# A change to a kernel

A Trainium2 kernel in Tile. Each change is traced through the code before it is run; then its result is given, and at the end why.

## The inputs

From the reference program:

~~~python
D_MODEL = 1024
BATCH = 1
SEQ = 1024
DEPTH = 1
SSD_HEADS = 16
SSD_HEAD_DIM = 64
SSD_WIDTH = SSD_HEADS * SSD_HEAD_DIM
SSD_GROUPS = 2
SSD_STATE = 128
CONV_WIDTH = 4
CHUNK = 128
CONV_CH = SSD_WIDTH + 2 * SSD_GROUPS * SSD_STATE
ATT_HEADS = 16
ATT_HEAD_DIM = 64
ATT_WIDTH = ATT_HEADS * ATT_HEAD_DIM
Q_BLOCK = 128
MIX_WIDTH = SSD_WIDTH + ATT_WIDTH
IN_SIZES = (SSD_WIDTH, CONV_CH, SSD_HEADS, ATT_WIDTH, ATT_WIDTH, ATT_WIDTH, ATT_HEADS)
IN_WIDTH = sum(IN_SIZES)
D_FF = 4 * D_MODEL
EPS = 1e-5
kernel_name = "hymba_ssd_fox_sqrelu_block"
_first_inputs = setup_inputs
_narrow_inputs = setup_inputs
~~~

The reference program's inputs, by name, type and shape:

~~~text
x: float32 [1, 1024, 1024]
norm_mix_w: float32 [1, 1024]
w_in: float32 [1, 1024, 5664]
conv_w: float32 [1, 4, 1536]
conv_b: float32 [1, 1536]
dt_bias: float32 [1, 16]
a_log: float32 [1, 16]
d_skip: float32 [1, 16]
ssd_norm_w: float32 [1, 1024]
f_bias: float32 [1, 16]
w_out: float32 [1, 2048, 1024]
norm_mlp_w: float32 [1, 1024]
w_up: float32 [1, 1024, 4096]
w_down: float32 [1, 4096, 1024]
norm_final_w: float32 [1024]
~~~

## The kernel

This version passes the check below. Parts that the changes do not touch are left out, as marked.

~~~python
from collections import deque
from contextlib import ExitStack
import concourse.bass as bass
import concourse.tile as tile
from concourse import mybir
from concourse._compat import with_exitstack
from concourse.masks import make_identity
F32 = mybir.dt.float32
F32R = mybir.dt.float32r
BF16 = mybir.dt.bfloat16
AF = mybir.ActivationFunctionType
ALU = mybir.AluOpType
AX = mybir.AxisListType
P = 128
T = 1024
D = 1024
NK = D // P
NT = T // P
SSD_W = 1024
NH = 16
HD = 64
GW = 512
GH = 8
COL_Z = 0
COL_X = 1024
COL_B = 2048
COL_C = 2304
COL_DT = 2560
COL_Q = 2576
COL_K = 3600
COL_V = 4624
COL_F = 5648
FF = 4096
NF = FF // P
EPS = 1e-5
NEG = -1e30
FLOOR = -3e38
STAG = 5
VLAG = 4
# ... lines 40 to 59 left out
):
# ... lines 61 to 64 left out
    wup = w_up[0]
    wdown = w_down[0]
    yout = out[0]
    kept = set()
    class Ordered:
        def __init__(self, engine, key):
            self.engine, self.key = engine, key
        def __getattr__(self, op):
            call = getattr(self.engine, op)
            def run(*args, **kw):
                i = call(*args, **kw)
                if self.key in kept:
                    tc.keep_in_program_order(i)
                return i
            return run
    ve, ac, gp, te, sy = (
        Ordered(e, k)
        for e, k in ((nc.vector, "v"), (nc.scalar, "a"), (nc.gpsimd, "g"), (nc.tensor, "t"), (nc.sync, "s"))
    )
    cp = ctx.enter_context(tc.tile_pool(name="cp", bufs=1))
    mp = ctx.enter_context(tc.tile_pool(name="mp", bufs=1))
    sp = ctx.enter_context(tc.tile_pool(name="sp", bufs=2))
    dp = ctx.enter_context(tc.tile_pool(name="dp", bufs=1, space=bass.MemoryType.DRAM))
    pp = ctx.enter_context(tc.tile_pool(name="pp", bufs=1, space=bass.MemoryType.PSUM))
    BUFS = {"hT": 16, "ws": 2, "w": 6, "q": 12, "v": 4, "p": 4, "p0": 4, "t": 6, "y": 2, "vt": 1}
    PBUFS = {"d": 2, "s": 3, "t": 2, "v": 1}
    def sb(tag, shape, dt, name):
        return mp.tile(shape, dt, name=name, tag=tag, bufs=BUFS[tag])
    def small(shape, tag, name, bufs=4):
        return sp.tile(shape, F32, name=name, tag=tag, bufs=bufs)
    def ps(tag, name):
        return pp.tile([P, 512], F32, name=name, tag=tag, bufs=PBUFS[tag])
    def r32(ap):
        return ap.bitcast(F32)
    xts = []
    def xload(tt):
        xt = sb("q", [P, D], F32, f"x{tt}")
        sy.dma_start(out=xt, in_=xin[tt * P:(tt + 1) * P, :])
        xts.append(xt)
# ... lines 104 to 106 left out
    sy.dma_start(out=mraw, in_=norm_mix_w.rearrange("o (c p) -> (o c) p", p=P))
    ident = cp.tile([P, P], F32, name="ident")
# ... lines 109 to 116 left out
    causal = cp.tile([P, 512], BF16, name="causal")
    ve.memset(causal[:, 0:384], 0.0)
    ve.tensor_copy(causal[:, 384:512], maskf)
    warm = cp.tile([P, 1], F32, name="warm")
    ve.memset(warm, 0.0)
    ac.activation(warm, warm, AF.Exp)
    prm = cp.tile([P, 84], F32, name="prm")
# ... lines 124 to 126 left out
    def conv_wt(j, ct):
        return prm[:, j * 12 + ct:j * 12 + ct + 1]
    def conv_bs(ct):
        return prm[:, 48 + ct:49 + ct]
    def mixw(k):
        return prm[:, 76 + k:77 + k]
    def ssdw(k):
        return prm[:, 60 + k:61 + k]
    def mlpw(k):
        return prm[:, 68 + k:69 + k]
    mhalf = cp.tile([P, 1], F32, name="mhalf")
    ve.memset(mhalf, -0.5)
    def rstd_of(ss, n, name, eps=EPS):
        v = small([P, 1], "rs_v", f"v_{name}")
        gp.tensor_scalar(out=v, in0=ss, scalar1=1.0 / n, scalar2=eps, op0=ALU.mult, op1=ALU.add)
        gp.tensor_tensor(out=v, in0=v, in1=mhalf, op=ALU.pow)
        return v
    def wload(src, name):
        ws = sb("ws", [P, NK, P], F32, f"ws_{name}")
        if not isinstance(src, (list, tuple)):
            src = [(src, 0, P)]
        for s, a, b in src:
            sy.dma_start(out=ws[:, :, a:b], in_=s)
        return ws
    def wsplit(ws, name, th="w", tl="w"):
        wh = sb(th, list(ws.shape), F32R, f"wh_{name}")
        wl = sb(tl, list(ws.shape), F32R, f"wl_{name}")
        m = ws.shape[1] // 2
        for ix in ((slice(None), slice(0, m)), (slice(None), slice(m, 2 * m))):
            gp.tensor_scalar(out=wh[ix], in0=ws[ix], scalar1=1.0, scalar2=1.0, op0=ALU.mult, op1=ALU.mult)
            ve.tensor_tensor(out=wl[ix], in0=ws[ix], in1=r32(wh[ix]), op=ALU.subtract)
        return wh, wl
    def wcols(w, c0, n=P):
        return w[:, c0:c0 + n].rearrange("(k p) c -> p k c", p=P)
    def norm_transpose(src_tiles, wt, hh, hl, th, name):
        for k in range(NK):
            pt = ps(("s", "t")[k % 2], f"nt_{name}_{th}_{k}")
            for ti in range(4):
                te.transpose(
                    pt[:, ti * P:(ti + 1) * P], src_tiles[ti][:, k * P:(k + 1) * P], ident
                )
            dh = hh[k][:, th * 512:(th + 1) * 512]
            dl = hl[k][:, th * 512:(th + 1) * 512]
            ac.activation(dh, pt, AF.Copy, scale=wt(k))
            ve.scalar_tensor_tensor(
                out=dl, in0=pt, scalar=wt(k), in1=r32(dh), op0=ALU.mult, op1=ALU.subtract
            )
    hh = [sb("hT", [P, T], F32R, f"hh{k}") for k in range(NK)]
    hl = [sb("hT", [P, T], F32R, f"hl{k}") for k in range(NK)]
    junk = sb("p", [P, D], F32, "xsq")
    def xscale(tt, by):
        xt = xts[tt]
        ss = small([P, 1], "ss1", f"ss_x{tt}")
        ac.activation(junk, xt, AF.Square, accum_out=ss)
        rs = rstd_of(ss, D, f"x{tt}")
        by.tensor_scalar(out=xt, in0=xt, scalar1=rs, scalar2=1.0, op0=ALU.mult, op1=ALU.mult)
    def xturn(pr, k2):
        pt = ps(("s", "t")[k2 % 2], f"nt_x_{pr}_{k2}")
        for kk in range(2):
# ... lines 186 to 189 left out
        parts = []
        for kk in range(2):
# ... lines 192 to 196 left out
        for k, src, dh in parts:
# ... lines 198 to 201 left out
    v_t = sb("p0", [P, NT, 32], F32, "g_v")
    def gates():
        g3 = [P, NT, 32]
        def row(ap):
            return ap.unsqueeze(1).to_broadcast(g3)
        e_t = sb("p0", g3, F32, "g_e")
        ve.scalar_tensor_tensor(out=e_t, in0=v_t, scalar=-1.0, in1=v_t, op0=ALU.mult, op1=ALU.max)
        ac.activation(e_t, e_t, AF.Exp, scale=-1.0)
        s_t = sb("p0", g3, F32, "g_s")
        ve.tensor_scalar_add(s_t, e_t, 2.0)
        ve.reciprocal(s_t, s_t)
        ve.tensor_tensor(out=s_t, in0=s_t, in1=e_t, op=ALU.mult)
        s2_t = sb("p0", g3, F32, "g_s2")
        ve.tensor_tensor(out=s2_t, in0=s_t, in1=s_t, op=ALU.mult)
# ... lines 216 to 221 left out
        ve.scalar_tensor_tensor(out=l_t, in0=l_t, scalar=2.0, in1=s_t, op0=ALU.add, op1=ALU.mult)
        ve.scalar_tensor_tensor(out=s_t, in0=v_t, scalar=0.0, in1=l_t, op0=ALU.max, op1=ALU.add)
# ... lines 224 to 227 left out
        ve.tensor_tensor(out=v_t, in0=s_t, in1=row(hdec), op=ALU.mult)
        sp_t = cp.tile([P, NT, NH], F32, name="g_sp")
        ve.tensor_copy(sp_t, s_t[:, :, 0:NH])
        a_t = sb("q", [32, T], F32, "g_a")
        for hf in range(2):
# ... lines 233 to 237 left out
    yT_d = dp.tile([2 * SSD_W, T], F32, name="yT_d")
    def mm(out, lhsT, rhs, start=True, stop=True):
        te.matmul(out, lhsT, rhs, start=start, stop=stop)
    def tr(out, in_, idn):
        te.transpose(out, in_, idn)
# ... lines 243 to 248 left out
    def push(prep, body):
        queue.append([list(prep) if prep else [], body])
    def after(n, fn):
        later.append([tick[0] + n, fn])
    def run_later(until):
        due = sorted((x for x in later if x[0] <= until), key=lambda x: x[0])
        later[:] = [x for x in later if x[0] > until]
        for _, fn in due:
            fn()
    def ahead():
        for job in list(queue)[:look[0]]:
            if job[0]:
                job[0].pop(0)()
                return
# ... lines 263 to 281 left out
    def drain():
        fill(1 << 30)
    def proj_mm(wh, wl, name, done):
        for th in range(2):
            pd = ps("d", f"pj_{name}_{th}")
            n = 0
            for k in range(NK):
                for a, b in ((wh, hh), (wh, hl), (wl, hh)):
                    mm(pd, a[:, k, :], b[k][:, th * 512:(th + 1) * 512], n == 0, n == 3 * NK - 1)
                    n += 1
                    if n < 3 * NK:
                        yield
            done(th, pd)
            yield
    low = [ve]
    def split_pieces(load, name, w, tag="w", tail=None):
        st = {}
        def first():
            st["s"] = load()
        def half(hf):
            src = st["s"]
            n = src.shape[-1]
# ... lines 304 to 324 left out
        return [first, lambda: half(0), lambda: half(1)]
    def prep_cols(src, name, w):
        return split_pieces(lambda: wload(src, name), name, w)
    def xbc_job(ct, name, res):
        w = []
        def body():
            raw = sb("p", [P, T], F32, f"raw_{name}")
            def done(th, pd):
                ac.copy(raw[:, th * 512:(th + 1) * 512], pd)
            yield from proj_mm(*w, name, done)
# ... lines 335 to 338 left out
            def tap(s):
                ve.scalar_tensor_tensor(
                    out=acc[:, s:], in0=raw[:, :T - s], scalar=conv_wt(3 - s, ct), in1=acc[:, s:],
                    op0=ALU.mult, op1=ALU.add,
                )
            def last():
                o = sb("q", [P, T], F32, f"xbc_{name}")
                ac.activation(raw, acc, AF.Tanh)
                ve.scalar_tensor_tensor(out=o, in0=raw, scalar=1.0, in1=acc, op0=ALU.add, op1=ALU.mult)
                res[name[:-1] if name[0] != "x" else name[2:]] = o
# ... lines 349 to 379 left out
    def xbc_jobs(g):
        res = {}
        xbc_job(8 + g, f"b{g}", res)
        xbc_job(10 + g, f"c{g}", res)
        xbc_job(4 * g, f"x{g}0", res)
        bc_job(g, res)
        for i in range(1, 4):
            xbc_job(4 * g + i, f"x{g}{i}", res)
        return res
    gw = sb("t", [P, NK, 32], F32, "gw")
    def z_weights(g, cb, nm0, w, gate=False):
        prep = []
        nk = 3 if gate else 4
        c0 = COL_Z + g * GW + cb * 256
        for k0 in range(0, NK, nk):
            m = min(nk, NK - k0)
            nm = f"z{g}_{cb}_{nm0}_{k0}"
            rows = win[k0 * P:(k0 + m) * P]
            def load(rows=rows, nm=nm, m=m):
                ws = sb("p" if gate else "ws", [P, m, 256], F32, f"ws{nm}")
                sy.dma_start(out=ws, in_=wcols(rows, c0, 256))
                return ws
            prep += split_pieces(load, nm, w, "q" if gate and k0 else "w", gw[:, k0:k0 + m, :] if gate else None)
        return prep
    def z_job(g, cb, tts, z, w=None, gate=False):
        prep = None
        nk = 3 if gate else 4
# ... lines 407 to 434 left out
        push(prep, body)
    def hb3(ap):
        return ap.unsqueeze(2).to_broadcast([P, GH, HD])
    def ssd_scan(g, res, z, nfill, pre):
# ... lines 439 to 446 left out
            def heads(i0, i1):
                for h in range(i0, i1):
                    cs = tq["cum"][:, c, h0 + h:h0 + h + 1]
                    ac.activation(e[:, h, :], e[:, h, :], AF.Relu, scale=-1.0, bias=cs)
            def expo():
                ac.activation(e, e, AF.Exp, scale=-1.0)
            def times():
                ve.tensor_tensor(
                    out=e, in0=e, in1=cbm[:, c, :].unsqueeze(1).to_broadcast([P, GH, P]), op=ALU.mult
                )
# ... lines 457 to 478 left out
        def put(c):
            yf = py_in.pop(c)
            py = ps("v", f"py{g}_{c}")
            for i in range(4):
                tr(py[:, i * P:(i + 1) * P], yf[:, i * P:(i + 1) * P], ident)
            yt = sb("p0", [P, 4, P], F32, f"yt{g}_{c}")
            ac.copy(yt.rearrange("p i t -> p (i t)"), py)
            sy.dma_start(
                out=yT_d[g * GW:(g + 1) * GW, c * P:(c + 1) * P].rearrange("(i p) t -> p i t", p=P), in_=yt
            )
# ... lines 489 to 519 left out
                t2 = sb("p0", [P, GH, HD], F32, f"yo{nm}")
# ... lines 521 to 531 left out
            yf = sb("p0", [P, GW], F32, f"y{nm}")
# ... lines 533 to 545 left out
    def qk_job(h):
        w = []
        def body():
# ... lines 549 to 553 left out
            gp.dma_start(out=k2[64:68, :], in_=ck_d[h])
            def done(th, pd):
                s = slice(th * 512, (th + 1) * 512)
                ac.activation(q1[0:64, s], pd[0:64], AF.Copy, scale=0.125)
# ... lines 558 to 561 left out
                def dup(o, i):
                    gp.tensor_scalar(
                        out=o, in0=r32(i), scalar1=1.0, scalar2=1.0, op0=ALU.mult, op1=ALU.mult
                    )
                def kpart():
                    ac.copy(k1[64:128, s], pd[64:128])
                    ve.tensor_tensor(
                        out=k2[0:64, s], in0=pd[64:128], in1=r32(k1[64:128, s]), op=ALU.subtract
                    )
# ... lines 571 to 575 left out
        push(
            prep_cols(
                [(wcols(win, COL_Q + h * HD, HD), 0, HD), (wcols(win, COL_K + h * HD, HD), HD, P)],
                f"qk{h}", w,
            ),
            body,
        )
    def v_job(pr):
        w = []
        def body():
            v2 = [sb("v", [P, NT, P], F32R, f"v{pr}_{a}") for a in range(2)]
            vts = []
            def done(hf, pd):
                vt = sb("vt", [P, 512], F32, f"vt{pr}_{hf}")
                ac.copy(vt, pd)
                vts.append(vt)
            def turn(hf):
                pt = ps("d", f"pv{pr}_{hf}")
                for j in range(4):
                    tr(pt[:, j * P:(j + 1) * P], vts[hf][:, j * P:(j + 1) * P], ident)
                p3 = pt.rearrange("p (j e) -> p j e", e=P)
                def split(a):
                    src = p3[:, :, a * HD:(a + 1) * HD]
                    dh = v2[a][:, hf * 4:hf * 4 + 4, 0:HD]
                    dl = v2[a][:, hf * 4:hf * 4 + 4, HD:P]
                    ac.copy(dh, src)
                    ve.tensor_tensor(out=dl, in0=src, in1=r32(dh), op=ALU.subtract)
                split(0)
                after(STAG, lambda: split(1))
            n = 0
            for _ in proj_mm(*w, f"v{pr}", done):
                n += 1
                if n == 36:
                    turn(0)
                yield
            after(VLAG, lambda: turn(1))
            vs[pr] = v2
        push(prep_cols(wcols(win, COL_V + pr * P), f"v{pr}", w), body)
    scores = {}
    part = {}
    def s_bank(h, i, b):
        q1, q2, k1, k2 = qks[h]
        nm = f"{h}_{i}"
        qs = slice(i * P, (i + 1) * P)
        n = (i + 1) * P
        nb = (n + 511) // 512
        if b == 0:
            part[h, i] = small([P, 2], "mx", f"mx{nm}"), small([P, 2], "sm", f"sm{nm}"), []
        mx, sm, ss = part[h, i]
        b0, b1 = b * 512, min(n, b * 512 + 512)
        w = b1 - b0
        last = b == nb - 1
        s = ps("s", f"s{nm}_{b}")
        mm(s[:, :w], q1[:, qs], k1[:, b0:b1], True, False)
        mm(s[:, :w], q2[0:68, qs], k2[0:68, b0:b1], False, True)
        if last:
            ve.tensor_tensor_reduce(
                out=s[:, :w], in0=s[:, :w], in1=causal[:, 512 - w:], op0=ALU.add, op1=ALU.max,
                scale=1.0, scalar=FLOOR, accum_out=mx[:, b:b + 1],
            )
        else:
            ve.reduce_max(out=mx[:, b:b + 1], in_=s[:, :w], axis=AX.X)
        ss.append((s, b0, w))
        if not last:
            return
        pt = sb("p", [P, T], F32, f"p{nm}") if i >= 4 else sb("p0", [P, 512], F32, f"p{nm}")
        if nb == 1:
            ve.tensor_scalar_mul(mx[:, 0:1], mx[:, 0:1], -1.0)
        else:
# ... lines 645 to 647 left out
            )
        for b, (s, b0, w) in enumerate(ss):
            ac.activation(
                pt[:, b0:b0 + w], s[:, :w], AF.Exp, bias=mx[:, 0:1], accum_out=sm[:, b:b + 1]
            )
        rs = small([P, 1], "rs", f"rs{nm}")
        if nb == 1:
            ve.reciprocal(rs, sm[:, 0:1])
        else:
            ve.tensor_tensor(out=rs, in0=sm[:, 0:1], in1=sm[:, 1:2], op=ALU.add)
            ve.reciprocal(rs, rs)
        for c0 in range(0, n, 512 if i == 7 else n):
            c1 = c0 + (512 if i == 7 else n)
            gp.tensor_scalar(
                out=pt[:, c0:c1], in0=pt[:, c0:c1], scalar1=rs, scalar2=1.0, op0=ALU.mult, op1=ALU.mult
            )
        scores[h, i] = pt
    turned = {}
    def tp_step(h, g, j):
        i0 = max(0, j - 4 * g)
        w0 = i0 * P
        tp = ps("t", f"tp{h}_{g}_{j}")
        for ii in range(i0, 4):
            tr(tp[:, ii * P:(ii + 1) * P], scores[h, 4 * g + ii][:, j * P:(j + 1) * P], ident)
        ph = sb("t", [P, 512], F32R, f"ph{h}_{g}_{j}")
        pl = sb("t", [P, 512], F32R, f"pl{h}_{g}_{j}")
        ac.copy(ph[:, w0:], tp[:, w0:])
        ve.tensor_tensor(out=pl[:, w0:], in0=tp[:, w0:], in1=r32(ph[:, w0:]), op=ALU.subtract)
        turned[h, g, j] = ph, pl, w0
    pos = {}
    def pv_step(h, g, j):
        nj = 4 * g + 4
        v = vs[h // 2][h % 2]
        if j == 0:
            pos[h, g] = ps("v", f"o{h}_{g}")
        po = pos[h, g]
        ph, pl, w0 = turned.pop((h, g, j))
        mm(po[:, w0:], v[:, j, :], ph[:, w0:], j == 0, False)
        mm(po[:, w0:], v[:, j, :], pl[:, w0:], False, j == nj - 1)
        if j == nj - 1:
            ob = sb("y", [64, 512], F32, f"ob{h}_{g}")
            ac.copy(ob, po[64:128])
            ve.tensor_tensor(out=ob, in0=ob, in1=po[0:64], op=ALU.add)
            sy.dma_start(
                out=yT_d[SSD_W + h * HD:SSD_W + (h + 1) * HD, g * 512:(g + 1) * 512], in_=ob
            )
    def s_cost(h, i, b):
        w = min((i + 1) * P - b * 512, 512)
        return 2 * max(w, 256)
    EG = 4
    h1 = {}
    def oproj_jobs(eg):
        w = []
        prep = []
        for e in range(EG):
            ee = eg * EG + e
            def load(ee=ee):
                ws = sb("ws", [P, D], F32, f"wso{ee}")
                sy.dma_start(out=ws, in_=wout[ee * P:(ee + 1) * P, :])
                return ws
            prep += split_pieces(load, f"o{ee}", w, "hT" if eg else ("w", "w", "q", "q")[e])
        yr = {}
        yy = {}
        def yload(th, e):
            ee = eg * EG + e
            yr[th, e] = sb("ws", [P, 512], F32, f"yr{ee}_{th}")
            sy.dma_start(out=yr[th, e], in_=yT_d[ee * P:(ee + 1) * P, th * 512:(th + 1) * 512])
        def ysplit(th, e, tag):
            ee = eg * EG + e
            src = yr[th, e]
            if tag in ("t", "y"):
                hi, lo = (sb(tag, [P, 512], F32R, f"yy{ee}_{th}_{i}") for i in range(2))
            else:
                y = sb(tag, [P, 2, 512], F32R, f"yy{ee}_{th}")
                hi, lo = y[:, 0, :], y[:, 1, :]
            yy[th, e] = hi, lo
            if ee < 8:
                ac.activation(hi, src, AF.Copy, scale=ssdw(ee))
                ve.scalar_tensor_tensor(
                    out=lo, in0=src, scalar=ssdw(ee), in1=r32(hi), op0=ALU.mult, op1=ALU.subtract
                )
            else:
                ac.copy(hi, src)
                ve.tensor_tensor(out=lo, in0=src, in1=r32(hi), op=ALU.subtract)
        if eg == 0:
            for e in range(2):
                prep.append(lambda e=e: yload(0, e))
            for e in range(2):
                prep.append(lambda e=e: ysplit(0, e, "v"))
                prep.append(lambda e=e: yload(0, e + 2))
        def ytag(th, e):
            if eg == 0:
                return "hT"
            if eg < EG - 1 or th == 0:
                return "vp"[th]
            return "t" if e < 3 else "y"
        def body():
            wo = [w[2 * e:2 * e + 2] for e in range(EG)]
            for th in range(2):
                for e in range(EG):
                    if (th, e) not in yr:
                        yload(th, e)
                    if (th, e) not in yy:
                        ysplit(th, e, ytag(th, e))
                ys = [yy[th, e] for e in range(EG)]
                for ti in range(4):
                    tt = th * 4 + ti
                    if tt not in h1:
                        h1[tt] = sb("q", [P, D], F32, f"h1_{tt}")
                        sy.dma_start(out=h1[tt], in_=xin[tt * P:(tt + 1) * P, :])
                    for dh in range(2):
                        pd = ps("ds"[dh] if eg else "d", f"po{eg}_{tt}_{dh}")
                        n = 0
                        for e in range(EG):
                            a = ys[e]
                            wh, wl = wo[e]
                            for yi, wt in ((0, wh), (0, wl), (1, wh)):
                                mm(
                                    pd, a[yi][:, ti * P:(ti + 1) * P], wt[:, dh * 512:(dh + 1) * 512],
                                    n == 0, n == 3 * EG - 1,
                                )
                                n += 1
                                if n < 3 * EG:
                                    yield
                        dst = h1[tt][:, dh * 512:(dh + 1) * 512]
                        ve.tensor_tensor(out=dst, in0=dst, in1=pd, op=ALU.add)
                        yield
        push(prep, body)
    z0 = {}
    wz = [], []
    prep = [z_weights(0, 0, 0, wz[0]), z_weights(0, 1, 0, wz[1], True)]
    for piece in prep[0][0::3]:
        piece()
    xload(2)
    xload(3)
    for piece in prep[1][0::3]:
        piece()
    sy.dma_start(out=gw[:, :, 0:16], in_=wcols(win, COL_DT, 16))
    sy.dma_start(out=gw[:, :, 16:32], in_=wcols(win, COL_F, 16))
    xload(4)
    xload(5)
    dskip = cp.tile([P, NH], F32, name="dskip")
    sy.dma_start(out=dskip, in_=d_skip[0].partition_broadcast(P))
    hbias = cp.tile([P, 32], F32, name="hbias")
    sy.dma_start(out=hbias[:, 0:16], in_=dt_bias[0].partition_broadcast(P))
    sy.dma_start(out=hbias[:, 16:32], in_=f_bias[0].partition_broadcast(P))
    xload(6)
    xload(7)
    hsgn = cp.tile([P, 32], F32, name="hsgn")
    ve.memset(hsgn[:, 0:16], 1.0)
    ve.memset(hsgn[:, 16:32], -1.0)
    hdec = cp.tile([P, 32], F32, name="hdec")
    ve.memset(hdec[:, 16:32], -1.0)
    sy.dma_start(out=hdec[:, 0:16], in_=a_log[0].partition_broadcast(P))
    praw = sb("t", [76, P], F32, "praw")
    sy.dma_start(out=praw[0:48], in_=conv_w.rearrange("o j (c p) -> (o j c) p", p=P))
    sy.dma_start(out=praw[48:60], in_=conv_b.rearrange("o (c p) -> (o c) p", p=P))
    sy.dma_start(out=praw[60:68], in_=ssd_norm_w.rearrange("o (c p) -> (o c) p", p=P))
    sy.dma_start(out=praw[68:76], in_=norm_mlp_w.rearrange("o (c p) -> (o c) p", p=P))
    kept.update("tvag")
    xscale(0, ve)
    xscale(1, ve)
    halves = [[p for i, p in enumerate(q) if i % 3] for q in prep]
    for k2 in range(4):
        if k2 == 2:
            low[0] = gp
        if k2 < 3:
            halves[0][k2]()
        if k2 == 2:
            halves[0][3]()
            low[0] = ve
        xturn(0, k2)
        if k2 >= 2:
            xscale(k2, gp if k2 == 2 else ve)
    for pr in range(4):
        if 0 < pr < 3:
            xscale(2 * pr + 2, gp)
            xscale(2 * pr + 3, ve)
        for cb in range(2):
# ... lines 827 to 835 left out
        if pr < 3:
            for k2 in range(4):
                xturn(pr + 1, k2)
        fill(12)
    kept.clear()
    ptr = ps("t", "ptr")
    te.transpose(ptr[:, 0:76], praw, ident[0:76, 0:76])
    ve.tensor_scalar_mul(prm[:, 0:60], ptr[:, 0:60], 0.5)
    ve.tensor_copy(prm[:, 60:76], ptr[:, 60:76])
# ... lines 845 to 850 left out
    ve.tensor_tensor_scan(
        out=c_t, data0=on_t, data1=a_t, initial=0.0, op0=ALU.mult, op1=ALU.add
    )
    ve.memset(on_t.rearrange("h (c l) -> h c l", l=P)[:, :, 0:1], 0.0)
    cum_t = sb("q", [32, T], F32, "g_cum")
    ve.tensor_tensor_scan(
        out=cum_t, data0=on_t, data1=a_t, initial=0.0, op0=ALU.mult, op1=ALU.add
    )
    cum_d = dp.tile([16, T], F32, name="cum_d")
    sy.dma_start(out=cum_d, in_=cum_t[0:16])
    cq_d = dp.tile([16, 4, T], F32, name="cq_d")
    ck_d = dp.tile([16, 4, T], F32, name="ck_d")
    c1 = sb("q", [32, T], F32R, "g_c1")
    ve.tensor_copy(c1, c_t)
    c2 = sb("q", [32, T], F32R, "g_c2")
    ve.tensor_tensor(out=c2, in0=c_t, in1=r32(c1), op=ALU.subtract)
    onr = sb("q", [32, T], F32R, "g_onr")
    ve.tensor_scalar(out=onr, in0=c_t, scalar1=0.0, scalar2=1.0, op0=ALU.mult, op1=ALU.add)
    sy.dma_start(out=cq_d[:, 0, :], in_=r32(c1[16:32]))
    sy.dma_start(out=cq_d[:, 1, :], in_=r32(onr[16:32]))
    sy.dma_start(out=cq_d[:, 2, :], in_=r32(c2[16:32]))
    sy.dma_start(out=cq_d[:, 3, :], in_=r32(onr[16:32]))
    n1 = sb("q", [32, T], F32R, "g_n1")
    ve.tensor_scalar_mul(n1, r32(c1), -1.0)
    n2 = sb("q", [32, T], F32R, "g_n2")
    ve.tensor_scalar_mul(n2, r32(c2), -1.0)
    sy.dma_start(out=ck_d[:, 0, :], in_=r32(onr[16:32]))
    sy.dma_start(out=ck_d[:, 1, :], in_=r32(n1[16:32]))
    sy.dma_start(out=ck_d[:, 2, :], in_=r32(onr[16:32]))
    sy.dma_start(out=ck_d[:, 3, :], in_=r32(n2[16:32]))
    ce_d = dp.tile([16, NT], F32, name="ce_d")
    sy.dma_start(
        out=ce_d, in_=cum_t[0:16].rearrange("h (c l) -> h c l", l=P)[:, :, P - 1]
    )
    cdb = cp.tile([P, NH, NT], F32, name="cdb")
    sy.dma_start(
        out=cdb.rearrange("p h c -> p (h c)"),
        in_=ce_d.rearrange("h c -> (h c)").partition_broadcast(P),
    )
    pt = ps("t", "tq_cum")
    for c in range(NT):
        te.transpose(pt[:, c * 32:(c + 1) * 32], cum_t[:, c * P:(c + 1) * P], ident[0:32, 0:32])
    tq = {"dt": sp_t}
    for nm in ("cum", "ecum", "dec"):
        tq[nm] = cp.tile([P, NT, NH], F32, name=f"tq_{nm}")
    ve.tensor_copy(tq["cum"], pt[:, 0:256].rearrange("p (c h) -> p c h", h=32)[:, :, 0:NH])
    ac.activation(tq["ecum"], tq["cum"], AF.Exp)
    ve.tensor_tensor(
        out=tq["dec"], in0=cdb.rearrange("p h c -> p c h"), in1=tq["cum"], op=ALU.subtract
    )
    ac.activation(tq["dec"], tq["dec"], AF.Exp)
    ac.activation(cdb, cdb, AF.Exp)
    res1, z1 = {}, {}
    for job in "bcxzyB":
# ... lines 905 to 908 left out
        else:
            ct = {"b": 9, "c": 11, "x": 4, "y": 5}[job]
            xbc_job(ct, {"b": "b1", "c": "c1", "x": "x10", "y": "x11"}[job], res1)
    while "3" not in res0:
        fill(1)
    kept.add("t")
    ssd_scan(0, res0, z0, (9, 8, 7), (28,))
    xbc_job(6, "x12", res1)
    xbc_job(7, "x13", res1)
    z_job(1, 1, range(4), z1)
    z_job(1, 0, range(4, NT), z1)
    z_job(1, 1, range(4, NT), z1)
    qk_job(0)
    v_job(0)
    while "3" not in res1:
        fill(1)
    ssd_scan(1, res1, z1, (8, 9, 8), (17,))
# ... lines 926 to 943 left out
        plan[h, g, j] = [(h + d, i, b) for d, i, b in turns.get(4 * g + j, ()) if h + d < NH]
    def width(h, g, j):
        return 512 - P * max(0, j - 4 * g)
    own = {}
    for n, st in enumerate(steps):
        c = 2 * width(*st)
        if n + 1 < len(steps):
            c += width(*steps[n + 1])
        for u in plan.get(st, ()):
            c += s_cost(*u)
        own[st] = c
    target = sum(own[st] for st in steps if st[0] == 3) / 12 + 3072
    debt = 0.0
    tp_step(*steps[0])
    for n, st in enumerate(steps):
        h, g, j = st
        if g == 0 and j == 0:
            if h + 2 < NH:
                qk_job(h + 2)
                if h % 2 == 0:
                    v_job(h // 2 + 1)
            if h + 3 == NH:
                look[0], every[0] = 1, 2
                oproj_jobs(0)
        if n + 1 < len(steps):
            tp_step(*steps[n + 1])
        debt += max(0.0, target - own[st])
        units = plan.get(st, ())
        total = int(debt / 512)
        debt -= 512 * total
        seq = [("s", u) for u in units]
        if j == 4 * g + 3:
            seq = [("v", st)] + seq + [None]
        else:
            seq = seq + [("v", st)]
        parts = len(seq)
        for k, unit in enumerate(seq):
            fill(total * (k + 1) // parts - total * k // parts)
            if unit is not None:
                (s_bank if unit[0] == "s" else pv_step)(*unit[1])
    kept.discard("t")
    drain()
    for eg in range(1, 4):
        oproj_jobs(eg)
    drain()
    gh = [sb("hT", [P, T], F32R, f"gh{k}") for k in range(NK)]
    gl = [sb("q" if k < 4 else "v", [P, T], F32R, f"gl{k}") for k in range(NK)]
    for th in range(2):
        nts = []
        for ti in range(4):
            tt = th * 4 + ti
            nt = sb("p", [P, D], F32, f"hn{tt}")
            ss = small([P, 1], "ss1", f"ss_m{tt}")
            ac.activation(nt, h1[tt], AF.Square, accum_out=ss)
            rs = rstd_of(ss, D, f"m{tt}")
            ve.tensor_scalar_mul(nt, h1[tt], rs)
            nts.append(nt)
        norm_transpose(nts, mlpw, gh, gl, th, "m")
    wfb = sb("ws", [P, D], F32, "wfb")
    sy.dma_start(out=wfb, in_=norm_final_w.partition_broadcast(P))
    FC = 2
    def mlp_up(c):
        us = []
        for f in range(FC):
            ff = c * FC + f
            ws = wload(wcols(wup, ff * P), f"up{ff}")
            wh, wl = wsplit(ws, f"up{ff}")
            row = []
            for th in range(2):
                pd = ps("d", f"pu{ff}_{th}")
                n = 0
                for k in range(NK):
                    for a, b in ((wh, gh), (wh, gl), (wl, gh)):
                        te.matmul(
                            pd, a[:, k, :], b[k][:, th * 512:(th + 1) * 512],
                            start=(n == 0), stop=(n == 3 * NK - 1),
                        )
                        n += 1
                u = sb("t", [P, 512], F32, f"u{ff}_{th}")
                ac.activation(u, pd, AF.Relu)
                gp.tensor_tensor(out=u, in0=u, in1=u, op=ALU.mult)
                uu = sb("hT" if th == 0 else "p", [P, 2, 512], F32R, f"uu{ff}_{th}")
                ac.copy(uu[:, 0, :], u)
                ve.tensor_tensor(out=uu[:, 1, :], in0=u, in1=r32(uu[:, 0, :]), op=ALU.subtract)
                row.append(uu)
            us.append(row)
        return us
    def mlp_wd(c):
        wd = []
        for f in range(FC):
            ff = c * FC + f
            ws = sb("ws", [P, D], F32, f"wsd{ff}")
            sy.dma_start(out=ws, in_=wdown[ff * P:(ff + 1) * P, :])
            tg = "w" if c == NCH - 1 or f == 1 else "hT"
            wd.append(wsplit(ws, f"dn{ff}", th=tg, tl=tg))
        return wd
    def mlp_down(c, us, wd):
        for tt in range(NT):
            for dh in range(2):
                pd = ps("st"[dh], f"pn{c}_{tt}_{dh}")
                n = 0
                for f in range(FC):
                    a = us[f][tt // 4]
                    wh, wl = wd[f]
                    sl = slice((tt % 4) * P, (tt % 4 + 1) * P)
                    for ui, w in ((0, wh), (0, wl), (1, wh)):
                        te.matmul(
                            pd, a[:, ui, sl], w[:, dh * 512:(dh + 1) * 512],
                            start=(n == 0), stop=(n == 3 * FC - 1),
                        )
                        n += 1
                dst = h1[tt][:, dh * 512:(dh + 1) * 512]
                ve.tensor_tensor(out=dst, in0=dst, in1=pd, op=ALU.add)
                if c == NCH - 1:
                    if tt == NT - 2:
                        kept.update("v")
                    final(tt, dh)
    fin = {}
    def final(tt, dh):
        if dh == 0:
            fin[tt] = sb("hT", [P, D], F32, f"fsq{tt}"), small([P, 2], "ss2", f"ss_f{tt}")
        sq, ss = fin[tt]
        sl = slice(dh * 512, (dh + 1) * 512)
        ac.activation(sq[:, sl], h1[tt][:, sl], AF.Square, accum_out=ss[:, dh:dh + 1])
        if dh == 0:
            return
        gp.tensor_tensor(out=ss[:, 0:1], in0=ss[:, 0:1], in1=ss[:, 1:2], op=ALU.add)
        rs = rstd_of(ss[:, 0:1], D, f"f{tt}")
        if tt:
            store(tt - 1, fin_rs[tt - 1])
        fin_rs[tt] = rs
        if tt == NT - 1:
            store(tt, rs)
    fin_rs = {}
    def store(tt, rs):
        sq = fin[tt][0]
        for hf in range(2):
            sl = slice(hf * 512, (hf + 1) * 512)
            if hf == 0 or tt >= NT - 2:
                ve.scalar_tensor_tensor(
                    out=sq[:, sl], in0=h1[tt][:, sl], scalar=rs, in1=wfb[:, sl], op0=ALU.mult, op1=ALU.mult
                )
            else:
                ac.activation(sq[:, sl], h1[tt][:, sl], AF.Copy, scale=rs)
                gp.tensor_tensor(out=sq[:, sl], in0=sq[:, sl], in1=wfb[:, sl], op=ALU.mult)
            (sy, ac)[hf if tt == NT - 1 else 0].dma_start(out=yout[tt * P:(tt + 1) * P, sl], in_=sq[:, sl])
    NCH = NF // FC
    us = mlp_up(0)
    for c in range(NCH):
        wd = mlp_wd(c)
        nxt = mlp_up(c + 1) if c + 1 < NCH else None
        mlp_down(c, us, wd)
        us = nxt
_INS = [
    "x", "norm_mix_w", "w_in", "conv_w", "conv_b", "dt_bias", "a_log", "d_skip", "ssd_norm_w",
    "f_bias", "w_out", "norm_mlp_w", "w_up", "w_down", "norm_final_w",
]
_OUTS = [((1, 1024, 1024), "float32")]
def kernel(**inputs):
    import numpy as _np
    import concourse.bacc as _bacc
    import concourse.tile as _tile
    from concourse import mybir as _mybir
    from concourse.bass_utils import run_bass_kernel_spmd as _run
    nc = _bacc.Bacc("TRN2", target_bir_lowering=False, num_devices=1)
    arrays, args = {}, []
    for name in _INS:
        a = _np.ascontiguousarray(inputs[name])
        arrays[f"in_{name}_dram"] = a
        args.append(
            nc.dram_tensor(f"in_{name}_dram", a.shape, _mybir.dt.from_np(a.dtype), kind="ExternalInput").ap()
        )
    for i, (shape, dtype) in enumerate(_OUTS):
        dt = _mybir.dt.from_np(_np.dtype(dtype))
        args.append(nc.dram_tensor(f"out_{i}_dram", shape, dt, kind="ExternalOutput").ap())
    with _tile.TileContext(nc) as tc:
        tile_hymba_block(tc, *args)
    r = _run(nc, [arrays], core_ids=[0])
    got = tuple(r.results[0][f"out_{i}_dram"] for i in range(len(_OUTS)))
    return got[0]
~~~

## The check

Each version is built for the chip and then run in the instruction-level simulator with its race detector on. The run must end, and the outputs must be finite and agree with the reference within bounds. A version can fail by a data race, a semaphore race, a deadlock, NaN or inf, wrong values, a read of memory that it has not written, or a refusal by the build. The simulator fills memory that was never written with NaN and refuses most reads of bytes that still belong to an earlier tile. Tile gives a tile its slot at its first write; tiles of one tag take their slots in the order in which the code first writes them, while other ready work may be reordered; a deadlock over slots is found when the kernel is built.

## Change 1, to the kernel above

~~~diff
--- before.py
+++ after.py
@@ -986,9 +986,14 @@
     for eg in range(1, 4):
         oproj_jobs(eg)
     drain()
-    gh = [sb("hT", [P, T], F32R, f"gh{k}") for k in range(NK)]
-    gl = [sb("q" if k < 4 else "v", [P, T], F32R, f"gl{k}") for k in range(NK)]
-    for th in range(2):
+    h1_d = dp.tile([T, D], F32, name="h1_d")
+    HK = NK // 2
+    gq = {m: [] for m in ("b11", "b21", "b22", "t1", "t2", "t3", "t4")}
+    def gtile(m, k):
+        o = sb("hT" if m in ("b11", "b21", "t1", "t2") else "q", [P, 2, 512], F32R, f"g_{m}_{k}")
+        gq[m].append(o)
+        return o
+    def norm_rows(th):
         nts = []
         for ti in range(4):
             tt = th * 4 + ti
@@ -997,89 +1002,280 @@
             ac.activation(nt, h1[tt], AF.Square, accum_out=ss)
             rs = rstd_of(ss, D, f"m{tt}")
             ve.tensor_scalar_mul(nt, h1[tt], rs)
+            sy.dma_start(out=h1_d[tt * P:(tt + 1) * P, :], in_=h1[tt])
             nts.append(nt)
-        norm_transpose(nts, mlpw, gh, gl, th, "m")
-    wfb = sb("ws", [P, D], F32, "wfb")
-    sy.dma_start(out=wfb, in_=norm_final_w.partition_broadcast(P))
-    FC = 2
-    def mlp_up(c):
-        us = []
-        for f in range(FC):
-            ff = c * FC + f
-            ws = wload(wcols(wup, ff * P), f"up{ff}")
-            wh, wl = wsplit(ws, f"up{ff}")
-            row = []
-            for th in range(2):
-                pd = ps("d", f"pu{ff}_{th}")
-                n = 0
-                for k in range(NK):
-                    for a, b in ((wh, gh), (wh, gl), (wl, gh)):
-                        te.matmul(
-                            pd, a[:, k, :], b[k][:, th * 512:(th + 1) * 512],
-                            start=(n == 0), stop=(n == 3 * NK - 1),
-                        )
-                        n += 1
-                u = sb("t", [P, 512], F32, f"u{ff}_{th}")
-                ac.activation(u, pd, AF.Relu)
-                gp.tensor_tensor(out=u, in0=u, in1=u, op=ALU.mult)
-                uu = sb("hT" if th == 0 else "p", [P, 2, 512], F32R, f"uu{ff}_{th}")
-                ac.copy(uu[:, 0, :], u)
-                ve.tensor_tensor(out=uu[:, 1, :], in0=u, in1=r32(uu[:, 0, :]), op=ALU.subtract)
-                row.append(uu)
-            us.append(row)
-        return us
-    def mlp_wd(c):
-        wd = []
-        for f in range(FC):
-            ff = c * FC + f
-            ws = sb("ws", [P, D], F32, f"wsd{ff}")
-            sy.dma_start(out=ws, in_=wdown[ff * P:(ff + 1) * P, :])
-            tg = "w" if c == NCH - 1 or f == 1 else "hT"
-            wd.append(wsplit(ws, f"dn{ff}", th=tg, tl=tg))
-        return wd
-    def mlp_down(c, us, wd):
-        for tt in range(NT):
-            for dh in range(2):
-                pd = ps("st"[dh], f"pn{c}_{tt}_{dh}")
-                n = 0
-                for f in range(FC):
-                    a = us[f][tt // 4]
-                    wh, wl = wd[f]
-                    sl = slice((tt % 4) * P, (tt % 4 + 1) * P)
-                    for ui, w in ((0, wh), (0, wl), (1, wh)):
-                        te.matmul(
-                            pd, a[:, ui, sl], w[:, dh * 512:(dh + 1) * 512],
-                            start=(n == 0), stop=(n == 3 * FC - 1),
-                        )
-                        n += 1
-                dst = h1[tt][:, dh * 512:(dh + 1) * 512]
-                ve.tensor_tensor(out=dst, in0=dst, in1=pd, op=ALU.add)
-                if c == NCH - 1:
-                    if tt == NT - 2:
-                        kept.update("v")
-                    final(tt, dh)
-    fin = {}
-    def final(tt, dh):
-        if dh == 0:
-            fin[tt] = sb("hT", [P, D], F32, f"fsq{tt}"), small([P, 2], "ss2", f"ss_f{tt}")
-        sq, ss = fin[tt]
-        sl = slice(dh * 512, (dh + 1) * 512)
-        ac.activation(sq[:, sl], h1[tt][:, sl], AF.Square, accum_out=ss[:, dh:dh + 1])
-        if dh == 0:
-            return
+        return nts
+    def turn(nts, k, th):
+        pt = ps(("s", "t")[k % 2], f"nt_m_{th}_{k}")
+        for ti in range(4):
+            te.transpose(pt[:, ti * P:(ti + 1) * P], nts[ti][:, k * P:(k + 1) * P], ident)
+        return pt
+    def quarter(m, k, pt, w):
+        o = gtile(m, k)
+        ac.activation(o[:, 0, :], pt, AF.Copy, scale=w)
+        ve.scalar_tensor_tensor(
+            out=o[:, 1, :], in0=pt, scalar=w, in1=r32(o[:, 0, :]), op0=ALU.mult, op1=ALU.subtract
+        )
+    def parts(o, src, low_by):
+        ac.copy(o[:, 0], src)
+        low_by.tensor_tensor(out=o[:, 1], in0=src, in1=r32(o[:, 0]), op=ALU.subtract)
+    cc = []
+    nts = norm_rows(0)
+    for k in range(HK):
+        cc.append(sb("q", [P, 2, 512], F32, f"cc{k}"))
+        for i, m in enumerate(("b11", "b21")):
+            kk = k + HK * i
+            pt = turn(nts, kk, 0)
+            quarter(m, k, pt, mlpw(kk))
+            ac.activation(cc[k][:, i, :], pt, AF.Copy, scale=mlpw(kk))
+    NPAIR = NF // 2
+    U = [P, 2, HK, P]
+    uraw, uop = {}, {}
+    def up_load(p):
+        uraw[p] = []
+        for hf in range(2):
+            ws = sb("v", [P, HK, 2 * P], F32, f"ws_up{p}_{hf}")
+            sy.dma_start(out=ws, in_=wcols(wup[hf * 512:(hf + 1) * 512], p * 2 * P, 2 * P))
+            uraw[p].append(ws)
+    def up_split(p, ms):
+        k1, k2 = uraw[p]
+        a11, a21, a12, a22 = k1[:, :, 0:P], k1[:, :, P:], k2[:, :, 0:P], k2[:, :, P:]
+        ops = uop.setdefault(p, {"a11": a11, "a12": a12, "a22": a22})
+        def add(m, x, y, op, by):
+            ops[m] = sb("p0", [P, HK, P], F32, f"us_{m}_{p}")
+            by.tensor_tensor(out=ops[m], in0=x, in1=y, op=op)
+        for m in ms:
+            if m == "s2":
+                add("s1", a21, a22, ALU.add, gp)
+                add("s2", ops["s1"], a11, ALU.subtract, gp)
+            elif m == "s3":
+                add("s3", a11, a21, ALU.subtract, gp)
+            elif m == "s4":
+                add("s4", a12, ops["s2"], ALU.subtract, ve)
+            o = sb("w", U, F32R, f"uo_{m}_{p}")
+            parts(o, ops[m], ve)
+            ops[m + "o"] = o
+    def up_prod(bank, p, m, b, first):
+        o = uop[p][m + "o"]
+        n = 0
+        for k in range(HK):
+            g = gq[b][k]
+            for x, y in ((0, 0), (0, 1), (1, 0)):
+                n += 1
+                te.matmul(
+                    bank, o[:, x, k, :], g[:, y, :], start=first and n == 1, stop=n == 3 * HK,
+                    skip_group_check=True,
+                )
+    uc_d = [dp.tile([P, 4, 7, P], F32, name=f"uc_d{p}") for p in range(NPAIR)]
+    UM = ("a11", "s1", "s3", "s2", "a12", "s4", "a22")
+    banks = {}
+    t1s = {}
+    def up_first(p):
+        a = banks[p, "a"] = ps("d", f"pu_a{p}")
+        up_prod(a, p, "a11", "b11", True)
+        t1s[p] = sb(("y", "y", "vt")[p % 3], [P, 512], F32, f"ut1_{p}")
+        ac.copy(t1s[p], a)
+    def up_second(p):
+        up_prod(banks[p, "a"], p, "a12", "b21", False)
+    def up_rest(p, between):
+        a = banks[p, "a"]
+        t1 = t1s[p]
+        st = [sb(("p", "p", "ws")[(4 * p + j) % 3], [P, 4, 2, P], F32, f"uc{p}_{j}") for j in range(4)]
+        def view(m):
+            j = UM.index(m)
+            return st[j // 2][:, :, j % 2, :]
+        def v3(ap):
+            return ap.rearrange("p (i t) -> p i t", t=P)
+        def tmp(nm):
+            return sb("t", [P, 512], F32, f"u{nm}_{p}")
+        def act(dst, src):
+            ac.activation(dst, src, AF.Relu)
+            ac.activation(dst, dst, AF.Square)
+        b = ps("s", f"pu_b{p}")
+        up_prod(b, p, "s2", "t2", True)
+        u2 = tmp("u2")
+        ve.tensor_tensor(out=u2, in0=b, in1=t1, op=ALU.add)
+        if between is not None:
+            between()
+        ac.activation(view("a11"), v3(a), AF.Relu)
+        ac.activation(view("a11"), view("a11"), AF.Square)
+        up_prod(b, p, "s3", "t3", False)
+        u3 = tmp("u3")
+        ve.tensor_tensor(out=u3, in0=b, in1=t1, op=ALU.add)
+        c = ps("t", f"pu_c{p}")
+        up_prod(c, p, "s1", "t1", True)
+        ve.tensor_tensor(out=u3, in0=c, in1=u3, op=ALU.add)
+        up_prod(b, p, "a22", "t4", False)
+        ac.activation(u3, u3, AF.Relu)
+        ac.activation(view("a22"), v3(u3), AF.Square)
+        c21 = tmp("c21")
+        ve.tensor_tensor(out=c21, in0=b, in1=t1, op=ALU.add)
+        ac.activation(c21, c21, AF.Relu)
+        ac.activation(view("a12"), v3(c21), AF.Square)
+        up_prod(c, p, "s4", "b22", False)
+        ve.tensor_tensor(out=u2, in0=c, in1=u2, op=ALU.add)
+        act(u2, u2)
+        a21 = v3(u2)
+        gp.tensor_tensor(out=view("s3"), in0=view("a11"), in1=a21, op=ALU.subtract)
+        gp.tensor_tensor(out=view("s1"), in0=a21, in1=view("a22"), op=ALU.add)
+        gp.tensor_tensor(out=view("s2"), in0=view("s1"), in1=view("a11"), op=ALU.subtract)
+        gp.tensor_tensor(out=view("s4"), in0=view("a12"), in1=view("s2"), op=ALU.subtract)
+        for j in range(4):
+            n = min(2, 7 - 2 * j)
+            sy.dma_start(out=uc_d[p][:, :, 2 * j:2 * j + n, :], in_=st[j][:, :, 0:n, :])
+    PRE = 2
+    ORDER = ("a11", "s2", "a12", "s3", "s1", "a22", "s4")
+    for p in range(PRE):
+        up_load(p)
+    up_split(0, ("a11", "a12"))
+    kept.add("t")
+    up_first(0)
+    up_second(0)
+    kept.discard("t")
+    nts = norm_rows(1)
+    pts = {}
+    kept.add("t")
+    for k in range(HK):
+        w1, w2 = mlpw(k), mlpw(k + HK)
+        p12 = turn(nts, k, 1)
+        c12 = sb("t", [P, 512], F32, f"c12_{k}")
+        ac.activation(c12, p12, AF.Copy, scale=w1)
+        ta = sb("ws", [P, 2, 512], F32, f"ta{k}")
+        ve.scalar_tensor_tensor(
+            out=ta[:, 0, :], in0=p12, scalar=w1, in1=cc[k][:, 0, :], op0=ALU.mult, op1=ALU.subtract
+        )
+        p22 = turn(nts, k + HK, 1)
+        ve.scalar_tensor_tensor(
+            out=ta[:, 1, :], in0=p22, scalar=w2, in1=ta[:, 0, :], op0=ALU.mult, op1=ALU.subtract
+        )
+        parts(gtile("t2", k), ta[:, 1, :], ve)
+        tb = sb("p", [P, 2, 512], F32, f"tb{k}")
+        ve.scalar_tensor_tensor(
+            out=tb[:, 0, :], in0=p22, scalar=w2, in1=c12, op0=ALU.mult, op1=ALU.subtract
+        )
+        parts(gtile("t3", k), tb[:, 0, :], ve)
+        quarter("b22", k, p22, w2)
+        parts(gtile("t1", k), ta[:, 0, :], gp)
+        gp.tensor_tensor(out=tb[:, 1, :], in0=cc[k][:, 1, :], in1=ta[:, 1, :], op=ALU.subtract)
+        parts(gtile("t4", k), tb[:, 1, :], gp)
+    for p in range(1, PRE):
+        up_split(p, ("a11", "a12"))
+        up_first(p)
+        up_second(p)
+    for p in range(NPAIR):
+        if p < PRE:
+            up_split(p, ("s2", "s3", "s1", "a22", "s4"))
+            up_rest(p, None)
+        else:
+            up_load(p)
+            up_split(p, ORDER)
+            up_first(p)
+            up_rest(p, lambda: up_second(p))
+    CP = 2
+    NCH = NPAIR // CP
+    uring = ("p", "q")
+    nu = [0]
+    draw, dop, us_in = {}, {}, {}
+    acc = {}
+    def down_load(p):
+        draw[p] = []
+        for f in range(2):
+            ws = sb("v", [P, D], F32, f"wsd{p}_{f}")
+            sy.dma_start(out=ws, in_=wdown[(2 * p + f) * P:(2 * p + f + 1) * P, :])
+            draw[p].append(ws)
+    nd = [0]
+    def down_split(p):
+        f1, f2 = draw[p]
+        b11, b12, b21, b22 = f1[:, 0:512], f1[:, 512:], f2[:, 0:512], f2[:, 512:]
+        src = {"b11": b11, "b21": b21, "b22": b22}
+        def add(m, x, y, op):
+            src[m] = sb("t", [P, 512], F32, f"ds_{m}_{p}")
+            gp.tensor_tensor(out=src[m], in0=x, in1=y, op=op)
+        def out(m):
+            tag = "w" if nd[0] % 22 < 6 else "hT"
+            nd[0] += 1
+            o = sb(tag, [P, 2, 512], F32R, f"do_{m}_{p}")
+            parts(o, src[m], ve)
+            dop[p, m] = o
+        out("b11")
+        add("t1", b12, b11, ALU.subtract)
+        out("t1")
+        add("t3", b22, b12, ALU.subtract)
+        out("t3")
+        add("t2", b22, src["t1"], ALU.subtract)
+        out("t2")
+        out("b21")
+        out("b22")
+        add("t4", b21, src["t2"], ALU.subtract)
+        out("t4")
+    def down_in(c, i):
+        for p in range(c * CP, (c + 1) * CP):
+            tag = "pq"[nu[0] % 8 // 4]
+            nu[0] += 2
+            lo = sb(tag, [P, 7, P], F32R, f"ul{p}_{i}")
+            hi = sb(tag, [P, 7, P], F32R, f"uh{p}_{i}")
+            sy.dma_start(out=r32(lo), in_=uc_d[p][:, i])
+            ac.copy(hi, r32(lo))
+            (gp if i % 4 < 3 else ve).tensor_tensor(out=lo, in0=r32(lo), in1=r32(hi), op=ALU.subtract)
+            us_in[p, i] = hi, lo
+    def down_mm(c, i):
+        last = c == NCH - 1
+        def prod(bank, m, b, first):
+            j = UM.index(m)
+            n, total = 0, 3 * CP
+            for p in range(c * CP, (c + 1) * CP):
+                w = dop[p, b]
+                for x, y in ((0, 0), (0, 1), (1, 0)):
+                    n += 1
+                    te.matmul(
+                        bank, us_in[p, i][x][:, j, :], w[:, y, :], start=first and n == 1,
+                        stop=n == total, skip_group_check=True,
+                    )
+        def read(bank, dst):
+            ve.tensor_tensor(out=dst, in0=dst, in1=bank, op=ALU.add)
+        h11, h12 = h1[i][:, 0:512], h1[i][:, 512:]
+        h21, h22 = h1[i + 4][:, 0:512], h1[i + 4][:, 512:]
+        nm = f"{c}_{i}"
+        ba = ps("d", f"pn_a{nm}")
+        prod(ba, "a11", "b11", True)
+        read(ba, h11)
+        bb = ps("s", f"pn_b{nm}")
+        prod(bb, "s1", "t1", True)
+        read(bb, h22)
+        bc = ps("t", f"pn_c{nm}")
+        prod(bc, "s3", "t3", True)
+        read(bc, h22)
+        prod(ba, "s2", "t2", False)
+        if c == 0:
+            acc[i] = sb("p0", [P, 512], F32, f"acc{i}")
+            ac.copy(acc[i], ba)
+        else:
+            read(ba, acc[i])
+        if last:
+            for dst in (h22, h12, h21):
+                gp.tensor_tensor(out=dst, in0=dst, in1=acc[i], op=ALU.add)
+        bd = ps("v", f"pn_d{nm}")
+        prod(bd, "a12", "b21", True)
+        read(bd, h11)
+        prod(bb, "s4", "b22", False)
+        read(bb, h12)
+        if last:
+            final(i)
+        prod(bc, "a22", "t4", False)
+        read(bc, h21)
+        if last:
+            final(i + 4)
+    def final(tt):
+        sq = sb("hT", [P, D], F32, f"fsq{tt}")
+        ss = small([P, 2], "ss2", f"ss_f{tt}")
+        for hf in (1, 0) if tt >= 4 else (0, 1):
+            sl = slice(hf * 512, (hf + 1) * 512)
+            ac.activation(sq[:, sl], h1[tt][:, sl], AF.Square, accum_out=ss[:, hf:hf + 1])
         gp.tensor_tensor(out=ss[:, 0:1], in0=ss[:, 0:1], in1=ss[:, 1:2], op=ALU.add)
         rs = rstd_of(ss[:, 0:1], D, f"f{tt}")
-        if tt:
-            store(tt - 1, fin_rs[tt - 1])
-        fin_rs[tt] = rs
-        if tt == NT - 1:
-            store(tt, rs)
-    fin_rs = {}
-    def store(tt, rs):
-        sq = fin[tt][0]
         for hf in range(2):
             sl = slice(hf * 512, (hf + 1) * 512)
-            if hf == 0 or tt >= NT - 2:
+            if hf == 0 or tt == NT - 1:
                 ve.scalar_tensor_tensor(
                     out=sq[:, sl], in0=h1[tt][:, sl], scalar=rs, in1=wfb[:, sl], op0=ALU.mult, op1=ALU.mult
                 )
@@ -1087,13 +1283,27 @@
                 ac.activation(sq[:, sl], h1[tt][:, sl], AF.Copy, scale=rs)
                 gp.tensor_tensor(out=sq[:, sl], in0=sq[:, sl], in1=wfb[:, sl], op=ALU.mult)
             (sy, ac)[hf if tt == NT - 1 else 0].dma_start(out=yout[tt * P:(tt + 1) * P, sl], in_=sq[:, sl])
-    NCH = NF // FC
-    us = mlp_up(0)
-    for c in range(NCH):
-        wd = mlp_wd(c)
-        nxt = mlp_up(c + 1) if c + 1 < NCH else None
-        mlp_down(c, us, wd)
-        us = nxt
+    for p in range(CP):
+        down_load(p)
+        down_split(p)
+    h1 = {}
+    for i in range(4):
+        for tt in (i, i + 4):
+            h1[tt] = sb("q", [P, D], F32, f"h1b_{tt}")
+            sy.dma_start(out=h1[tt], in_=h1_d[tt * P:(tt + 1) * P, :])
+        if i < 2:
+            down_in(0, i)
+    wfb = sb("ws", [P, D], F32, "wfb")
+    sy.dma_start(out=wfb, in_=norm_final_w.partition_broadcast(P))
+    slots = [(c, i) for c in range(NCH) for i in range(4)]
+    for n, (c, i) in enumerate(slots):
+        if c + 1 < NCH and i % 2 == 0:
+            down_load((c + 1) * CP + i // 2)
+        down_mm(c, i)
+        if n + 2 < len(slots):
+            down_in(*slots[n + 2])
+        if c + 1 < NCH and i % 2 == 1:
+            down_split((c + 1) * CP + i // 2)
 _INS = [
     "x", "norm_mix_w", "w_in", "conv_w", "conv_b", "dt_bias", "a_log", "d_skip", "ssd_norm_w",
     "f_bias", "w_out", "norm_mlp_w", "w_up", "w_down", "norm_final_w",
~~~

### Trace

1. The hunks.
- Hunk 1a: drops `gh`/`gl`; adds DRAM `h1_d`, `gtile` (tags "hT", "q"), `norm_rows`.
- Hunk 1b: spills `h1` to `h1_d`; adds `turn` (PSUM "s"/"t"), `quarter`, `parts`, `cc` ("q").
- Hunk 1c: Strassen-Winograd up projection: `up_load` ("v"), `up_split` ("p0", "w"), `up_first` (PSUM "d", `t1s` on "y"/"vt"), `up_rest` ("p", "ws", "t", DRAM `uc_d`).
- Hunk 1d: second-half loop (`c12` "t", `ta` "ws", `tb` "p").
- Hunk 1e: down projection: "v", "t", "w"/"hT", "p"/"q", `acc` "p0", PSUM "d", "s", "t", "v"; new `final`.
- Hunk 2: driver; `h1` reloaded into "q"; `wfb` moved.
Left out: `fill`, `split_pieces`, `z_job`, `ssd_scan` bodies; their tile sizes are not guessed.

2. Space. Does any tag grow? Every new tile is at most 4 KiB per partition: `U` = 2·4·128·4 = 4096, `[P,7,P]` = 3584, `st` 4096. "p0" tiles are 2048, equal to `[P,512]`; "y", "vt", "t" 2048. PSUM tags keep 2+3+2+1 = 8 banks. Nothing grows.

3. Tag "q" (12 slots) before the up loop. Eight `h1` tiles are live. `norm_rows(0)` reads and spills h1[0..3], freeing four. `cc0..3` take four: 8 live. `norm_rows(1)` frees h1[4..7]. Trip k writes t3, b22, t4: after k=1, 6 plus `cc1..3` at most 4 = 10. Trip 2: t3, b22, t4 are written while cc2, cc3 live: 6+3+2 = 11. Trip 3: 9 + cc3 + t3 + b22 = 12; t4 is the 13th, but `cc[3]` is last read by `gp.tensor_tensor(out=tb[:, 1, :], in0=cc[k][:, 1, :]...)`, which precedes `parts(gtile("t4", k)...)`. It fits exactly.

4. Tag "hT": b11, b21, t1, t2 × 4 = 16 of 16; earlier "hT" tiles are consumed by the drained out-projection.

5. Tag "p" in the second-half loop. Four `hn4..7` tiles fill all four slots. Trip k=0 writes `tb = sb("p", ...)`, a fifth. A slot frees only when some `hn` has been read by all its transposes: each `turn(nts, k, 1)` reads all four `nts[ti]`, so none frees until `turn(nts, 7, 1)` in trip k=3. Can all eight turns run before `tb0` is first written? Banks: trip k uses `("s","t")[k % 2]` for both p12 (k) and p22 (k+4), the same parity. Trips 0 and 2 use "s" (3 slots): p12_0, p22_0, p12_2, p22_2; trips 1 and 3 use "t" (2 slots): p12_1, p22_1, p12_3, p22_3.

6. Which banks free without `tb`? p22_k is read by `out=tb[:, 0, :], in0=p22`, so it is held until `tb{k}` gets a slot. p12_k is read by the `c12` copy and the `ta[:, 0, :]` write. "s": p12_0 frees after `ta0`; p22_0 held; p12_2 and p22_2 take the other two; fits. "t": p12_1, p22_1 fill both; p12_1 frees after `c12_1` and `ta1`; p12_3 takes it; p22_3 needs p12_3 released, which needs `ta3[:, 0, :]` written.

7. Tag "ws" has 2 slots. `ta0`, `ta1` hold them. `ta{k}` is read by `gp.tensor_tensor(out=tb[:, 1, :], in0=cc[k][:, 1, :], in1=ta[:, 1, :])`, which writes `tb{k}` and needs its slot (tb's first write in code order is `tb[:, 0, :]`). So `ta0` and `ta1` stay live until `tb0`, `tb1` exist. `ta2` and `ta3` get no slot. The `hn` tiles are not to be released early: `norm_rows` writes them before the loop and turn 7 still reads them.

8. The cycle, closed by hand:
- `tb0` first write needs a "p" slot → needs an `hn` released → needs `turn(nts, 7, 1)` (p22_3).
- p22_3 needs a "t" bank; the two are held by p22_1 (awaiting `tb1`, which follows `tb0` in tag order) and by p12_3 (or by p12_1's slot reused for it).
- p12_3 is released only after `ta3[:, 0, :]`, needing a "ws" slot held by `ta0`/`ta1`, awaiting `tb0`/`tb1`.
Could p22_3 take the freed slot ahead of p12_3? Tiles of one tag are first written in code order, so p12_3 comes first; `kept.add("t")` also fixes TensorE order. The same order puts p22_1 before p12_3. `PBUFS["t"]` is 2, `BUFS["p"]` is 4, `BUFS["ws"]` is 2, all unchanged. No schedule breaks this cycle; it is a slot deadlock, found when the kernel is built.

9. Check that the four `hn` really use "p": the context line `nt = sb("p", [P, D], F32, f"hn{tt}")` lies between hunks and is unchanged; `norm_rows(1)` appends four. In the passing code no fifth "p" tile was needed while transposes ran, since `gh`/`gl` were on other tags.

10. Could the build refuse something earlier, at tracing? `skip_group_check=True` is a new `matmul` keyword; the Trainium skill does not say whether it exists. `sy.dma_start(out=r32(lo), ...)` is F32 to F32, no cast, legal on the SP queue. In `down_in`, `lo` is declared F32R and written by DMA through an F32 view, then rewritten with an F32R output; the matmul reads the rewritten value. GpSimd operands: `ta`, `tb`, `cc`, views, `acc`, `h1` are all SBUF. VectorE ops take one PSUM input each (`in0=b, in1=t1`; `in1=bank`). No certain refusal shows.

11. PSUM accumulation after mid-group reads. Bank `a`: start on the first of 12 matmuls, copy to `t1s`, then `up_second` with `first=False` accumulates. The Trainium skill, page "PSUM — Partial Sum Buffer", states that the last-matmul flag leaves the written-bits set and that a synchronised read in mid-group is allowed. Each group has its own bank tile.

12. Algebra, briefly. P1=a11·b11; T1=B12−B11, T2=B22−T1, T3=B22−B12, T4=B21−T2 (sign folded). u2=P6+P1; u3=P6+P7+P1, plus P5 gives C22; b+P(a22,t4)+P1 gives C21; c=P5+P3 plus u2 gives C12. These match Winograd. Down: h11 gets P1+P2; h22 gets P5+P7+acc; h12 P5+P3+acc; h21 P7+P4+acc, with acc=P1+P6. Consistent.

13. Remaining slots. Tag "w" (6): pair 0 holds a11o, a12o until `up_second(0)`, then frees; seven operands per pair rotate as products finish. `t1s` 0, 1 on "y" (2 slots). Down phase "q": 8 `h1b` plus four `ul`/`uh`; "p" four; `acc` fills "p0" with four. These are tight, but apart from pair 0's `a11` and `a12` operands and `t1s` 0 they lie after the loop of step 8.

14. Weighing. The cycle among "p" (`tb`), PSUM "t" (p22_3) and "ws" (`ta3`) holds on every schedule and is met at build, ahead of any simulated race or value error. A refusal of an operand or keyword at tracing is possible but unsupported by the printed lines. The forecast is a slot deadlock reported by the build.

Verdict before the run: it deadlocks (chance of passing: 3 in 100).

### Result

The version deadlocked.

~~~text
DeadlockException: Deadlock detected!
Tile uo_s4_0_10721 (needed by I-10722, InstTensorCopy from kernel.py::75) is waiting for a slot of tag 'w' of pool 'mp' (bufs=6); all of that tag's slots are held by uo_a11_1_10668, uo_a12_1_10671, uo_a22_0_10716, uo_s1_0_10713, uo_s2_0_10705, uo_s3_0_10710.
Tile us_s4_1_10832 (needed by I-10833, InstTensorTensor from kernel.py::75) is waiting for a slot of tag 'p0' of pool 'mp' (bufs=4); all of that tag's slots are held by us_s1_1_10814, us_s2_1_10816, us_s3_1_10821, us_s4_0_10719.
Tile nt_m_1_7_10644 (needed by I-10645, InstMatmult from kernel.py::75) is waiting for a slot of tag 't' of pool 'pp' (bufs=2); all of that tag's slots are held by nt_m_1_3_10635, nt_m_1_5_10578.
Tile tb0_10554 (needed by I-10555, InstTensorScalarPtr from kernel.py::75) is waiting for a slot of tag 'p' of pool 'mp' (bufs=4); all of that tag's slots are held by hn4_10504, hn5_10512, hn6_10520, hn7_10528.
Tile ta2_10609 (needed by I-10610, InstTensorScalarPtr from kernel.py::75) is waiting for a slot of tag 'ws' of pool 'mp' (bufs=2); all of that tag's slots are held by ta0_10543, ta1_10576.
Tile ws_up3_1_11079 (needed by I-11080, InstDMACopy from kernel.py::75) is waiting for a slot of tag 'v' of pool 'mp' (bufs=4); all of that tag's slots are held by ws_up1_1_10469, ws_up2_0_10927, ws_up2_1_10929, ws_up3_0_11077.
If the tiles on a line above must be live at the same time, raise bufs= for their tag or give some of them another tag.
  line 1329, in kernel: with _tile.TileContext(nc) as tc:
~~~

## Trying a fix

Step 8 found it: `tb0` lacks a "p" slot behind `hn4`-`hn7` (bufs=4); `nt_m_1_7`, step 8's p22_3, lacks a "t" bank behind `nt_m_1_3` and `nt_m_1_5`; `ta2` lacks "ws" behind `ta0`, `ta1`. The repair gives `tb` two 2 KiB "p0" tiles.

~~~diff
--- before.py
+++ after.py
@@ -1150,13 +1150,13 @@
         )
         parts(gtile("t2", k), ta[:, 1, :], ve)
-        tb = sb("p", [P, 2, 512], F32, f"tb{k}")
+        tb = [sb("p0", [P, 512], F32, f"tb{k}_{i}") for i in range(2)]
         ve.scalar_tensor_tensor(
-            out=tb[:, 0, :], in0=p22, scalar=w2, in1=c12, op0=ALU.mult, op1=ALU.subtract
+            out=tb[0], in0=p22, scalar=w2, in1=c12, op0=ALU.mult, op1=ALU.subtract
         )
-        parts(gtile("t3", k), tb[:, 0, :], ve)
+        parts(gtile("t3", k), tb[0], ve)
         quarter("b22", k, p22, w2)
         parts(gtile("t1", k), ta[:, 0, :], gp)
-        gp.tensor_tensor(out=tb[:, 1, :], in0=cc[k][:, 1, :], in1=ta[:, 1, :], op=ALU.subtract)
-        parts(gtile("t4", k), tb[:, 1, :], gp)
+        gp.tensor_tensor(out=tb[1], in0=cc[k][:, 1, :], in1=ta[:, 1, :], op=ALU.subtract)
+        parts(gtile("t4", k), tb[1], gp)
     for p in range(1, PRE):
         up_split(p, ("a11", "a12"))
~~~

In the loop "p0" serves only `tb`, two tiles a trip against four slots, so each trip completes without the `hn` slots. "p0" already holds 2 KiB tiles; nothing grows. Counts in program order then close: "q" reaches 12 and "hT" 16. From pair 2 on, seven operands share six "w" slots, but the product of `a11` frees one without `s4`. Races and values of the new up and down projections, never yet run, remain the risk. Chance of passing: 82 in 100.

The patched version passed the check.

The run confirms that the build ends and that the simulator finds no race and no wrong value; the patched version was not run on a chip. The patch cures the fault and keeps the whole change. It gives up some freedom: the later `us_` tiles take "p0" slots after `tb`. By the code, four "ws" slots for `ta` would also break the cycle, but they add 8 KiB per partition to the at least 202 KiB that the tags of `mp` take, which passes the about 208 KiB that the Trainium skill, page "SBUF — State Buffer", gives as usable; no run tried that.

## Why change 1 failed

By the check, a tile takes its slot at its first write, in code order within its tag; it keeps the slot until its last access, which for the `hn` tiles is a read. A wait over tags that closes on itself stops the build. Before the change, four `hn` tiles filled the tag too, but in SBUF `norm_transpose` wrote only `gh` and `gl`, on other tags, so every transpose could run.

On a chip. The build stops while the instructions are being ordered, so no program exists and nothing reaches a chip.

The trace in hindsight. Step 8 decided it, and its cycle stands after the run.

Step 3 is right on the `h1` tiles and on the peak of 12, but "6 plus `cc1..3` at most 4 = 10" miscounts: `cc1..3` is 3 tiles, and trip 1's `t4` is written after the last read of `cc1`, so 8 slots suffice. Its 11 for trip 2 also overcounts: `t4` is written after the last read of `cc2`, so 10 slots suffice. Step 13 leaves out pair 1's `a11` and `a12` operands. The message shows them holding "w" slots; their matmuls follow the stuck `turn` in the order that `kept.add("t")` keeps.

The patched version, differing only in `tb`, settles for the simulator the doubts on `skip_group_check`, the mid-group PSUM reads, the algebra and the later slot counts.

To carry over. When a change allocates a tile inside a loop on a tag whose slots are all held by tiles that the loop's last trip still reads, follow that wait through the other tags the loop uses. If those reads in the last trip wait for a slot that is released only after the new tile is written, the build deadlocks.
